# A change to a kernel

A Trainium2 kernel in raw Bass for eight cores. Each change is traced through the code before it is run; then its result is given, and at the end why.

## The inputs

From the reference program:

~~~python
D_MODEL = 1024
BATCH = 8
SEQ = 2048
DEPTH = 4
N_META = 16
EXPAND = 2
D_INNER = EXPAND * D_MODEL
POOL_WINDOWS = (2, 4, 8, 16)
N_POOL_GROUPS = len(POOL_WINDOWS)
POOL_GROUP = D_INNER // N_POOL_GROUPS
GLA_HEADS = 4
GLA_DK_TOTAL = D_INNER // 2
GLA_DK = GLA_DK_TOTAL // GLA_HEADS
GLA_DV = D_INNER // GLA_HEADS
GATE_RANK = 16
GATE_TAU = 16.0
CHUNK = 64
EPS = 1e-6
N_POOL_LAYERS = (DEPTH + 1) // 2
N_GLA_LAYERS = DEPTH // 2
GLA_IN = 2 * GLA_DK_TOTAL + 2 * D_INNER + GATE_RANK
kernel_name = "hybrid_pool_gla_meta_trunk"
def setup_inputs(seed: int = 0) -> dict:
    key = jax.random.key(seed)
    ks = jax.random.split(key, 16)
    f32 = jnp.float32
    nrm = lambda k, shape, s: jax.random.normal(k, shape, f32) * s
    return {
        "x": nrm(ks[0], (BATCH, SEQ, D_MODEL), 1.0),
        "meta": nrm(ks[1], (N_META, D_MODEL), 1.0),
        "final_norm": 1.0 + nrm(ks[2], (D_MODEL,), 0.02),
        "pool_norm": 1.0 + nrm(ks[3], (N_POOL_LAYERS, D_MODEL), 0.02),
        "pool_w_in": nrm(ks[4], (N_POOL_LAYERS, D_MODEL, 2 * D_INNER), D_MODEL ** -0.5),
        "pool_w_grp": nrm(ks[5], (N_POOL_LAYERS, N_POOL_GROUPS, POOL_GROUP, POOL_GROUP), POOL_GROUP ** -0.5),
        "pool_scale": 1.0 + nrm(ks[6], (N_POOL_LAYERS, D_INNER), 0.02),
        "pool_w_out": nrm(ks[7], (N_POOL_LAYERS, D_INNER, D_MODEL), D_INNER ** -0.5),
        "gla_norm": 1.0 + nrm(ks[8], (N_GLA_LAYERS, D_MODEL), 0.02),
        "gla_w_in": nrm(ks[9], (N_GLA_LAYERS, D_MODEL, GLA_IN), D_MODEL ** -0.5),
        "gla_w_gate2": nrm(ks[10], (N_GLA_LAYERS, GATE_RANK, GLA_DK_TOTAL), GATE_RANK ** -0.5),
        "gla_b_gate": nrm(ks[11], (N_GLA_LAYERS, GLA_DK_TOTAL), 0.1),
        "gla_head_norm": 1.0 + nrm(ks[12], (N_GLA_LAYERS, D_INNER), 0.02),
        "gla_w_out": nrm(ks[13], (N_GLA_LAYERS, D_INNER, D_MODEL), D_INNER ** -0.5),
    }
~~~

## The kernel

This version passes the check below. Parts that the changes do not touch are left out, as marked.

~~~python
from contextlib import ExitStack
import heapq
import numpy as np
import concourse.bass as bass
import concourse.mybir as mybir
from concourse.bass_utils import run_bass_kernel_spmd
F32 = mybir.dt.float32
BF16 = mybir.dt.bfloat16
AF = mybir.ActivationFunctionType
ALU = mybir.AluOpType
D = 1024
SEQ = 2048
NMETA = 16
L = SEQ + NMETA
# ... lines 15 to 19 left out
class Buf:
    __slots__ = ("name", "lw", "rd", "psum", "lo", "hi", "phase", "over")
    def __init__(self, name, psum=False, lo=None, hi=None, phase=None):
        self.name = name
        self.lw = None
        self.rd = []
        self.psum = psum
        self.lo, self.hi, self.phase = lo, hi, phase
        self.over = []
class Op:
    __slots__ = ("i", "eng", "fn", "deps", "dur", "tail", "sem", "bytes", "idx", "semval", "done", "prio", "users", "nd", "vc", "start", "lat", "port", "boost")
class Prog:
# ... lines 32 to 40 left out
        deps = {}
# ... lines 42 to 68 left out
        op.deps = deps
# ... lines 70 to 72 left out
        op.eng, op.fn, op.dur, op.tail = eng, fn, dur, tail
# ... lines 74 to 78 left out
    def op(self, eng, fn, reads, writes, dur, tail=150.0, port=False):
        o = self._new(eng, fn, reads, writes, dur, tail)
        o.port = port
        return o
    def dma(self, queue, sem, fn, reads, writes, nbytes, lat=0.0):
        op = self._new(queue, fn, reads, writes, 570.0 if queue == "pool" else 60.0, 0.0)
        op.lat = lat
        op.sem, op.bytes = sem, nbytes
        self.dsems.setdefault(sem, 0)
        return op
    def schedule(self):
# ... lines 90 to 103 left out
        def release(o):
            t = 0.0
            for d in o.deps:
                do = ops[d]
                lat = self.SEM + (self.PE_SLACK if o.eng == "pe" else 0.0)
                if do.eng == o.eng and do.sem is None:
# ... lines 110 to 117 left out
        while left:
# ... lines 119 to 149 left out
            if o.sem is None:
# ... lines 151 to 179 left out
    def place(self):
# ... lines 181 to 183 left out
        for e in ENGS:
            for o in self.order[e]:
                if o.sem is None:
                    cnt[e] += 1
                    o.idx = cnt[e]
        for o in self.seq:
            if o.sem is not None:
# ... lines 191 to 195 left out
        for o in self.seq:
            k = known[o.eng]
            waits = {}
            for d, raw in sorted(o.deps.items(), reverse=True):
                do = ops[d]
                if do.sem is None:
# ... lines 202 to 216 left out
            for key, val in waits.items():
                for d in o.deps:
                    do = ops[d]
                    dk = do.eng if do.sem is None else do.sem
# ... lines 221 to 226 left out
            if o.sem is None:
# ... lines 228 to 231 left out
            self.q[o.eng].append((waits, o))
    def emit(self, nc, E):
# ... lines 234 to 236 left out
        def replay(e, h):
            for waits, o in self.q[e]:
# ... lines 239 to 243 left out
                if o.sem is not None:
# ... lines 245 to 251 left out
        def _(h):
            replay("act", h)
        @block.vector
        def _(h):
            replay("dve", h)
        @block.gpsimd
        def _(h):
            replay("pool", h)
        @block.sync
# ... lines 261 to 269 stand in the diff
            inv[g, t] = float(w) / min(t + 1, w)
    c[:, 256:320] = inv.reshape(1, 64)
    return c
BLOCKS = [([0, 1], 0, 144)] + [([2 * k, 2 * k + 1], 144 + 256 * (k - 1), 256) for k in range(1, 8)] + [([16], 1936, 128)]
NB = len(BLOCKS)
# ... lines 275 to 282 stand in the diff
    return 0 if i == 0 else NMETA + (i - 1) * 128
# ... lines 284 to 288 left out
def build(n_layers=4):
    nc = bass.Bass("TRN2", target_bir_lowering=False, dynamic_dma_scratch_size=4096)
# ... lines 291 to 336 stand in the diff
        ("ke0", 6144, BF16, [128, 2, 256]), ("ke1", 7168, BF16, [128, 2, 256]),
# ... lines 338 to 344 left out
        ("sg1", 24192, F32, [128, 2, 256]), ("gs1", 24192, F32, [128, 2, 256]),
# ... lines 346 to 362 stand in the diff
    for name, lo, dtype, shape in plan:
        size = (2 if dtype == BF16 else 4) * int(np.prod(shape[1:]))
        T[name] = nc.alloc_sbuf_tensor_at(name, shape, dtype, offset=base + lo)
        b = Buf(name, lo=lo, hi=lo + size)
# ... lines 367 to 370 left out
        A[name] = b
    yTT = [nc.alloc_sbuf_tensor_at("yTT%d" % i, [128, 2, 4, 128], BF16, offset=base + 26240 + 2048 * i) for i in range(3)]
    def mm(reads, writes, lst, side=1):
        dur = 0.0
        for o_, l_, r_, st, sp_ in lst:
            dur += max(28.0, (free_n(r_) / 2.4 + 2.5) / side)
        def fn(e):
            ins = None
            for o_, l_, r_, st, sp_ in lst:
                ins = e.matmul(o_, lhsT=l_, rhs=r_, start=st, stop=sp_)
            return ins
        P.op("pe", fn, reads, writes, dur, 170.0)
    def act(reads, writes, out_, in_, func, scale=1.0, bias=0.0, psum=False):
        dur = free_n(in_) / 1.2 + (165.0 if psum else 200.0)
        for v in (scale, bias):
            if not isinstance(v, float):
                dur += 93.0
        kw = {}
        if not (isinstance(bias, float) and bias == 0.0):
            kw["bias"] = bias
        return P.op("act", lambda e: e.activation(out=out_, in_=in_, func=func, scale=scale, **kw), reads, writes, dur, 60.0)
    def dve_dur(n):
        return n / 0.96 + 150.0
    def stt(reads, writes, out_, a, s, b, op0, op1):
        P.op("dve", lambda e: e.scalar_tensor_tensor(out=out_, in0=a, scalar=s, in1=b, op0=op0, op1=op1),
             reads, writes, dve_dur(free_n(out_)) + (0.0 if isinstance(s, float) else 55.0), 40.0, not any(b_.psum for b_ in reads))
    def tt(eng, reads, writes, out_, a, b, op):
        n = free_n(out_)
        P.op(eng, lambda e: e.tensor_tensor(out=out_, in0=a, in1=b, op=op), reads, writes,
             dve_dur(n) if eng == "dve" else n * 1.95 + 180.0, 60.0, not any(b_.psum for b_ in reads))
    def copy(eng, reads, writes, out_, a):
        n = free_n(out_)
        P.op(eng, lambda e: e.tensor_copy(out=out_, in_=a), reads, writes,
             dve_dur(n) if eng == "dve" else n * 1.0 + 190.0, 60.0, eng == "pool")
    def dma(queue, sem, out_, in_, reads, writes, nbytes):
        P.dma(queue, sem, lambda q: q.dma_start(out=out_, in_=in_), reads, writes, nbytes)
    b_tri, b_iw, b_seg, b_kem, b_mtri = Buf("tri"), Buf("iw"), Buf("seg"), Buf("kem"), Buf("mtri")
    b_ones, b_eps, b_nb = Buf("ones"), Buf("eps"), Buf("nb")
# ... lines 409 to 412 left out
    P.op("pool", lambda e: e.memset(seg[:, :].rearrange("p (s m) -> p s m", s=4)[:, :, 0:1], 0.0), [], [b_seg], 200.0)
    def warm(k):
        mm([b_ones], [bank[0]], [(PS[0][:, 0:128], ones[:], ones[:], True, True) for _ in range(k)])
    pscale = lambda j, c: vec[:, 16 * j + c:16 * j + c + 1]
# ... lines 417 to 423 stand in the diff
        if after is not None:
            op.deps[after.i] = True
# ... lines 426 to 437 left out
        for _ in range(min(k, len(pend))):
            pend.pop(0)[1]()
    def load_unit(ui):
        if ui >= len(units):
            return
        li, u = units[ui]
        s = ui % 2
        W = Wt[s]
        if li % 2 == 0:
            if ui == 0:
# ... lines 448 to 453 stand in the diff
                          "Wi%d%d" % (p, q), Wb[s][p][2 * q:2 * q + 2])
# ... lines 455 to 476 left out
    def defer(k, fn):
        later.append([k, fn])
# ... lines 479 to 490 left out
    def proj_bank():
        b = projs[0][rot[0] % len(projs[0])]
        rot[0] += 1
        return b
    orot = [0]
    outs = [(4, 5, 6)]
    def out_bank():
        b = outs[0][orot[0] % len(outs[0])]
        orot[0] += 1
        return b
    statb = [7]
    def fold(ui, part):
        s = ui % 2
        W = Wt[s]
# ... lines 505 to 507 left out
        for mt in (2 * part, 2 * part + 1):
# ... lines 509 to 519 left out
    def fold_later(ui):
# ... lines 521 to 586 stand in the diff
        mm([hnTb[t_] for t_ in tiles] + [b_wglr], [bank[b]],
# ... lines 588 to 619 stand in the diff
            po = PS[b][:, 0:2 * w].rearrange("p (f m) -> p f m", f=2)
# ... lines 621 to 628 stand in the diff
        outs[0] = (4, 5, 6)
        statb[0] = 7
        for gi in range(4):
            ui = ui0 + gi
# ... lines 633 to 635 left out
            W = Wt[s]
            Wc = W[0][:, :].rearrange("p (kc n) -> p kc n", kc=8)
            Wz = W[1][:, :].rearrange("p (k kc n) -> p k kc n", k=2, kc=8)
            Wo = W[2][:, :].rearrange("p (oc n) -> p oc n", oc=4)
            def pool_block(bi, gi=gi, ui=ui, s=s, Wo=Wo, w=w, u=u, Wc=Wc, Wz=Wz):
# ... lines 641 to 659 left out
                def uproj(ks=(0, 1)):
# ... lines 661 to 667 left out
                    for k in ks:
                        b = proj_bank()
                        pu = PS[b][:, 0:2 * n].rearrange("p (f m) -> p f m", f=2)
                        mm(rd + Wb[s][0], [bank[b]],
                           [(pu[:, f, :], Wc[:, kc, (2 * k + f) * 128:(2 * k + f + 1) * 128], hnT[:, kc, c0:c0 + n], kc == 0, kc == 7)
                            for f in range(2) for kc in range(8)])
                        for f in range(2):
                            act([bank[b], b_vec], [A[Un]], U[:, 2 * k + f, 16:16 + n], pu[:, f, :], AF.Copy,
# ... lines 676 to 682 stand in the diff
                            load_unit(ui + 2)
                    e_ = 16 + n
                    steps = {2: [], 4: [("SA", "U", 14, 1), ("SB", "SA", 16, 2)],
# ... lines 686 to 692 left out
                    if w == 2:
                        fin = "SA" if bi % 2 else "SB"
                        tt("pool", [A[Un]], [A[fin]], T[fin][:, :, 16:e_], U[:, :, 15:e_ - 1], U[:, :, 16:e_], ALU.subtract)
                        if bi == 0:
                            P.op("pool", lambda e, fin=fin: e.memset(T[fin][:, :, 16:17], 0.0), [], [A[fin]], 200.0)
                        F = T[fin]
                        stt([A[fin], A[Yn]], [A[Yn]], Y[:, :, 0:n], F[:, :, 16:e_], 0.5, Y[:, :, 0:n], ALU.mult, ALU.mult)
                        defer(LAG[w], finish)
# ... lines 701 to 718 stand in the diff
            parts = [pool_block(bi) for bi in range(NB)]
            for bi, (zproj, uproj, chain) in enumerate(parts):
                if li == 0 and gi == 0:
# ... lines 722 to 751 stand in the diff
                pump(3 if bi > 1 or ui > 0 else 0)
# ... lines 753 to 758 stand in the diff
    def gla_layer(li, ui0):
        j = li // 2
        last = li == n_layers - 1
        steps = [(hd, bi) for hd in range(4) for bi in range(NB)]
        NS = len(steps)
# ... lines 764 to 766 left out
        def offs_of(bi):
# ... lines 768 to 774 stand in the diff
            return s, [W[0][:, 0:2048].rearrange("p (kc n) -> p kc n", kc=8), W[0][:, 2048:4096].rearrange("p (kc n) -> p kc n", kc=8),
                       W[1][:, :].rearrange("p (kc n) -> p kc n", kc=8), W[2][:, :].rearrange("p (kc n) -> p kc n", kc=8),
                       W[3][:, :].rearrange("p (oc n) -> p oc n", oc=4)]
        def gates(k_):
            if k_ >= NS:
                return
            hd, bi = steps[k_]
            tiles, c0, n = BLOCKS[bi]
# ... lines 783 to 839 left out
        def v(k_):
# ... lines 841 to 844 left out
            for t_, o, m in offs_of(bi):
# ... lines 846 to 854 left out
                act([bank[b]], [A[vn]], T[vn][:, :], PS[b][:, :], AF.Copy, psum=True)
        def z(k_):
            hd, bi = steps[k_]
            s, (Wq, Wk, Wv, Wz, Wo) = weights(hd)
# ... lines 859 to 865 stand in the diff
                    gn = "gs%d" % (2 * ((bi + 1) % 2) + k)
                    gs, gsb = T[gn][:, :, :].rearrange("p a b -> p (a b)"), A[gn]
                    act([bank[b]], [gsb], gs, PS[b][:, :], AF.Exp, scale=-1.0, psum=True)
                    act([gsb], [gsb], gs, gs, AF.Ln, bias=1.0)
# ... lines 870 to 872 left out
            sz, b_sz = T["sz%d" % (k_ % 3)], A["sz%d" % (k_ % 3)]
# ... lines 874 to 884 left out
        def att(k_):
            hd, bi = steps[k_]
            tiles, c0, n = BLOCKS[bi]
            par = k_ % 2
            qe, ke, am, b_am = T["qe%d" % par], T["ke%d" % par], T["am%d" % par], A["am%d" % par]
            todo = [x for x in offs_of(bi) if not (last and x[0] == 0)]
            lhs = lambda t_, o, dc: kem[:, dc, :, :].rearrange("p a b -> p (a b)") if t_ == 0 else ke[:, dc, o:o + 128]
# ... lines 892 to 898 stand in the diff
                    tt("dve", [bank[3], b_mk], [b_am], am[:, o:o + m], PS[3][:, o:o + m], mk[:, 0:m], ALU.mult)
        def core(k_, k):
            hd, bi = steps[k_]
            t_, o, m = offs_of(bi)[k]
            par = k_ % 2
            qe, am = T["qe%d" % par], T["am%d" % par]
            b_qe, b_am = A["qe%d" % par], A["am%d" % par]
            sz, b_sz = T["sz%d" % (k_ % 3)], A["sz%d" % (k_ % 3)]
# ... lines 907 to 909 left out
            if tok(bi):
# ... lines 911 to 914 left out
                st, b_st = T["st%d" % k], A["st%d" % k]
                P.op("act", lambda e: e.activation(out=T["sq0"][:], in_=PS[5][:, :], func=AF.Square, accum_out=st[:, 0:1]),
                     [bank[5]], [A["sq0"], b_st], 620.0, 60.0)
                act([b_st, b_eps], [b_st], st[:, 0:1], st[:, 0:1], AF.Ln, scale=1.0 / 512, bias=epsc[:, 0:1])
                act([b_st], [b_st], st[:, 0:1], st[:, 0:1], AF.Exp, scale=-0.5)
                gn = "gs%d" % (2 * ((bi + 1) % 2) + k)
# ... lines 921 to 926 stand in the diff
                po = PS[5][:, 0:4 * m].rearrange("p (f m) -> p f m", f=4)
                lst = []
                sn = ["Sb%d%d" % ((t_ + 1) % 2, dc) for dc in range(2)]
                for ec in range(4):
                    lst.append((po[:, ec, :], vb[:, ec * 128:(ec + 1) * 128], am[:, o:o + m], True, t_ == 0))
                    if t_ > 0:
                        for dc in range(2):
                            lst.append((po[:, ec, :], T[sn[dc]][:, ec * 128:(ec + 1) * 128], qe[:, dc, o:o + m], False, dc == 1))
# ... lines 935 to 947 stand in the diff
            if t_ == NT - 1:
# ... lines 949 to 966 left out
        def scale(k_):
            hd, bi = steps[k_]
            if tok(bi):
                return
            tiles, c0, n = BLOCKS[bi]
# ... lines 972 to 985 stand in the diff
        slot()
# ... lines 987 to 992 left out
        for k_, (hd, bi) in enumerate(steps):
# ... lines 994 to 996 left out
            if bi == 0:
                s = ui % 2
                for q in range(4):
                    wo = Wt[s][3][:, 1024 * q:1024 * q + 1024]
                    P.op("dve", lambda e, wo=wo, q=q, hd=hd: e.tensor_scalar(out=wo, in0=wo, scalar1=hnorm(j, hd * 4 + q), scalar2=None, op0=ALU.mult),
# ... lines 1002 to 1009 stand in the diff
            slot()
# ... lines 1011 to 1019 left out
            defer(1, lambda k_=k_: scale(k_))
            def finish(k_=k_, hd=hd, bi=bi, ui=ui):
                s, (Wq, Wk, Wv, Wz, Wo) = weights(hd)
# ... lines 1023 to 1039 stand in the diff
                fold_later(ui + 1)
            if bi == NB - 1:
                assert not pend
# ... lines 1043 to 1055 stand in the diff
    for _ in range(40):
        slot()
    P.schedule()
# ... lines 1059 to 1062 left out
    for o in P.ops:
        if o.sem is not None and o.sem.startswith("out"):
# ... lines 1065 to 1073 left out
def prep_inputs(x, meta, final_norm, pool_norm, pool_w_in, pool_w_grp, pool_scale, pool_w_out,
# ... lines 1075 to 1080 left out
    for li in range(4):
        j = li // 2
        for gi in range(4):
            W = wp[4 * li + gi]
# ... lines 1085 to 1103 left out
    wglrp = np.zeros((2, 128, 8, 32), np.float32)
    wg2p = np.zeros((2, 128, 1024), np.float32)
    for j in range(2):
        vecp[:, 16 * j:16 * j + 16] = pool_scale[j].reshape(16, 128).T
        vecp[:, 32 + 16 * j:48 + 16 * j] = gla_head_norm[j].reshape(16, 128).T
        vecp[:, 64 + 8 * j:72 + 8 * j] = gla_b_gate[j].reshape(8, 128).T
        wglrp[j, :, :, 0:16] = gla_w_in[j][:, 6144:6160].reshape(8, 128, 16).transpose(1, 0, 2)
        for q in range(4):
# ... lines 1112 to 1131 stand in the diff
                             gla_norm, gla_w_in, gla_w_gate2, gla_b_gate, gla_head_norm, gla_w_out)
    if _n_layers not in _NC_CACHE:
# ... lines 1134 to 1138 left out
~~~

## The check

Each version is built for the chip and then run in the instruction-level simulator with its race detector on. The run must end, and the outputs must be finite and agree with the reference within bounds. A version can fail by a data race, a semaphore race, a deadlock, NaN or inf, wrong values, a read of memory that it has not written, or a refusal by the build. The simulator fills memory that was never written with NaN and refuses most reads of bytes that still belong to an earlier tile. The race detector takes semaphore waits and drains, with what follows from them, as order. Queue order serves between TensorE's matmuls and transposes, except in the row-tile case below; on another engine it does not order a compute instruction's write after an earlier compute instruction's read, whatever the distance. It also counts as data races, when nothing orders them, two engines on one PSUM bank and 32-partition quadrant, reads included; two matmuls from different row tiles of one tiling mode into one bank and quadrant; and two Pool instructions in which different Q7 cores both read or both write the same 16 partitions, the cores being counted from each operand's start partition. A wait on an engine's compute instruction covers its earlier compute instructions. Most reads of SBUF or PSUM bytes last written under another tensor's name are refused, padding included.

## Change 1, to the kernel above

~~~diff
--- before.py
+++ after.py
@@ -261,9 +261,10 @@
         def _(h):
             replay("sp", h)
 def host_consts():
-    c = np.zeros((128, 512), np.float32)
+    c = np.zeros((128, 384), np.float32)
     c[:, 320:336] = np.tile(np.concatenate([np.triu(np.ones((16, 16), np.float32)), np.zeros((16, 16), np.float32)]), (4, 1))
-    c[:, 0:128] = c[:, 128:256] = np.triu(np.ones((128, 128), np.float32))
+    c[:, 0:128] = np.triu(np.ones((128, 128), np.float32))
+    c[:, 128:256] = np.eye(128, dtype=np.float32)
     inv = np.ones((4, 16), np.float32)
     for g, w in enumerate(WINS):
         for t in range(16):
@@ -275,8 +276,7 @@
 BOOST = 8000.0
 LAZY = 4
 LZ = (1,)
-FT = NB - 2
-FB = NB - 2
+PEN = (1, 2, 3)
 GROUPS = (1, 3, 2, 0)
 LAG = {2: 2, 4: 2, 8: 4, 16: 4}
 def tile_col0(i):
@@ -291,46 +291,46 @@
     dt = lambda name, shape: nc.dram_tensor(name, shape, F32, kind="ExternalInput").ap()
     x = dt("x", [128, 8 * L])
     gainT = dt("gainT", [128, 40])
+    gainR = dt("gainR", [5, 1024])
     wpack = dt("wpack", [16, 128, 16384])
     vecp = dt("vecp", [128, 80])
     wglrp = dt("wglrp", [2, 128, 8 * 32])
     wg2p = dt("wg2p", [2, 128, 1024])
-    cst = dt("cst", [128, 512])
+    cst = dt("cst", [128, 384])
     out = nc.dram_tensor("out", [128, 8 * SEQ], F32, kind="ExternalOutput").ap()
     P = Prog()
     es = ExitStack()
     E = es.enter_context
     sb = lambda name, shape, dtype: E(nc.sbuf_tensor(name, shape, dtype))
     hS = sb("h", [128, 8 * L], F32)
-    hB = [hS[:, 8 * c0:8 * (c0 + n)].rearrange("p (k n) -> p k n", k=8) for _, c0, n in BLOCKS]
+    h0 = hS[:, 0:8 * BLOCKS[0][2]].rearrange("p (k n) -> p k n", k=8)
+    hT = [None] + [hS[:, 8 * c0:8 * (c0 + n)].rearrange("p (k n) -> p k n", n=D) for _, c0, n in BLOCKS[1:]]
     hnT = sb("hnT", [128, 8, L], BF16)
     Wt = [[sb("W%d%d" % (s, p), [128, 4096], BF16) for p in range(4)] for s in range(2)]
-    tri = sb("tri", [128, 256], BF16)
+    tri = sb("tri", [128, 128], BF16)
     seg = sb("seg", [128, 512], BF16)
     kem = sb("kem", [128, 2, 4, 32], BF16)
     mtri = sb("mtri", [128, 16], BF16)
     ones = sb("ones", [128, 128], BF16)
-    invw = sb("invw", [128, 64], F32)
+    invw = sb("invw", [128, 48], F32)
     vec = sb("vec", [128, 80], F32)
     nbias = sb("nbias", [128, 16], F32)
     gT = sb("gT", [128, 40], F32)
     epsc = sb("epsc", [128, 1], F32)
+    nst = sb("nst", [128, 2], F32)
     Wglr = sb("Wglr", [128, 8, 32], BF16)
     wg2 = sb("wg2", [128, 512], BF16)
     glrT = sb("glrT", [128, L], BF16)
-    sqA = sb("sqA", [128, 4, 256], F32)
-    sqh_ = [sb("sqh%d" % i, [128, 256], BF16) for i in range(2)]
-    sql_ = [sb("sql%d" % i, [128, 256], BF16) for i in range(2)]
+    gB = sb("gB", [128, D], F32)
     PS = [E(nc.psum_tensor("ps%d" % i, [128, 512], F32)) for i in range(8)]
     bank = [Buf("bank%d" % i, psum=True) for i in range(8)]
-    hb = [Buf("h%d" % i) for i in range(NB)]
+    hb = [[Buf("h%d%d" % (i, k)) for k in range(max(1, BLOCKS[i][2] // 128))] for i in range(NB)]
     hnTb = [Buf("hnT%d" % i) for i in range(NT)]
     Wb = [[[Buf("W%d%d%d" % (s, p, q)) for q in range(4)] for p in range(4)] for s in range(2)]
     b_vec, b_gT = Buf("vec"), Buf("gT")
     b_glrT = [Buf("glrT%d" % i) for i in range(NB)]
     b_wglr, b_wg2 = Buf("wglr"), [Buf("wg2a"), Buf("wg2b")]
-    b_sqA = Buf("sqA")
-    b_sqh_, b_sql_ = [Buf("sqh0"), Buf("sqh1")], [Buf("sql0"), Buf("sql1")]
+    b_gB, b_nst = Buf("gB"), [Buf("nst0"), Buf("nst1")]
     plan = [
         ("Eq", 0, F32, [128, 2, 256]), ("Ek", 2048, F32, [128, 2, 256]),
         ("qe0", 4096, BF16, [128, 2, 256]), ("qe1", 5120, BF16, [128, 2, 256]),
@@ -346,17 +346,19 @@
         ("Y0", 26240, BF16, [128, 4, 256]), ("sz0", 26240, BF16, [128, 4, 256]),
         ("Y1", 28288, BF16, [128, 4, 256]), ("sz1", 28288, BF16, [128, 4, 256]),
         ("Y2", 30336, BF16, [128, 4, 256]), ("sz2", 30336, BF16, [128, 4, 256]),
-        ("U1", 32384, F32, [128, 4, 272]), ("onesf", 0, F32, [128, 128]), ("sqT", 22144, F32, [128, 8, 128]), ("yt", 32384, F32, [128, 4, 256]),
+        ("U1", 32384, F32, [128, 4, 272]), ("onesf", 0, F32, [128, 128]), ("grow", 512, F32, [128, 1024]), ("idn", 4608, BF16, [128, 128]), ("hn2", 5120, BF16, [128, 1024]), ("hn3", 7168, BF16, [128, 1024]), ("yt", 32384, F32, [128, 4, 256]),
         ("SA", 36736, F32, [128, 4, 272]), ("o2", 36736, BF16, [128, 4, 128]), ("o2s", 37760, F32, [128, 2, 128]),
-        ("rs", 38784, F32, [128, 256]), ("os", 39808, BF16, [128, 256]), ("am0", 40320, BF16, [128, 256]),
-        ("am1", 41088, BF16, [128, 256]),
+        ("rs", 38784, F32, [128, 144]), ("os", 39360, BF16, [128, 144]), ("am0", 39648, BF16, [128, 256]),
+        ("am1", 40160, BF16, [128, 256]),
         ("gs2", 32384, F32, [128, 2, 256]), ("gs3", 34432, F32, [128, 2, 256]),
         ("sq0", 36736, BF16, [128, 512]), ("y0", 37760, BF16, [128, 512]), ("y1", 38784, BF16, [128, 512]),
-        ("st0", 40832, F32, [128, 1]), ("st1", 40864, F32, [128, 1]),
+        ("st0", 40672, F32, [128, 1]), ("st1", 40704, F32, [128, 1]),
         ("yT00", 26240, BF16, [128, 4, 128]), ("yT01", 27264, BF16, [128, 4, 128]), ("yT10", 28288, BF16, [128, 4, 128]),
-        ("yT11", 29312, BF16, [128, 4, 128]), ("yT20", 30336, BF16, [128, 4, 128]), ("yT21", 31360, BF16, [128, 4, 128]), ("Sb10", 41600, BF16, [128, 512]), ("Sb11", 42624, BF16, [128, 512]),
+        ("yT11", 29312, BF16, [128, 4, 128]), ("yT20", 30336, BF16, [128, 4, 128]), ("yT21", 31360, BF16, [128, 4, 128]), ("Sb10", 41664, BF16, [128, 512]), ("Sb11", 42688, BF16, [128, 512]),
+        ("hn0", 43712, BF16, [128, 1024]), ("hn1", 45760, BF16, [128, 1024]),
+        ("sqA", 43712, F32, [128, 4, 144]), ("sqh", 41088, BF16, [128, 144]), ("sql", 41376, BF16, [128, 144]),
     ]
-    ARENA = 43648
+    ARENA = 47808
     arena = sb("arena", [128, ARENA // 4], F32)
     base = nc.sbuf_base - ARENA
     A, T = {}, {}
@@ -417,7 +419,7 @@
     hnorm = lambda j, c: vec[:, 32 + 16 * j + c:32 + 16 * j + c + 1]
     def load_x(bi):
         tiles, c0, n = BLOCKS[bi]
-        dma("pool", "x%d" % bi, hS[:, 8 * c0:8 * (c0 + n)], x[:, 8 * c0:8 * (c0 + n)], [], [hb[bi]], 128 * 8 * n * 4)
+        dma("pool", "x%d" % bi, hS[:, 8 * c0:8 * (c0 + n)], x[:, 8 * c0:8 * (c0 + n)], [], hb[bi], 128 * 8 * n * 4)
     units = [(li, u) for li in range(n_layers) for u in range(4)]
     def wload(ui, p, c0, c1, dst, name, bufs, after=None):
         op = P.dma("pool", name, lambda q: q.dma_start(out=dst, in_=wpack[ui][:, c0:c1]), [], bufs, 128 * (c1 - c0) * 4)
@@ -448,6 +450,7 @@
                 wg_at[ui] = (Wt[1][2][:, 2048:4096], Wb[1][2][2:4])
                 load_x(0)
                 load_x(1)
+                dma("pool", "cst5", T["idn"][:], cst[:, 128:256], [], [A["idn"]], 65536)
                 wload(ui, 2, 0, 2048, wg_at[ui][0], "Wg", Wb[1][2][2:4])
                 def piece(p, q):
                     wload(ui, p, 4096 * p + 2048 * q, 4096 * p + 2048 * q + 2048, W[p][:, 2048 * q:2048 * q + 2048],
@@ -521,66 +524,72 @@
         if ui < len(units) and units[ui][0] % 2 == 0:
             for part in range(4):
                 defer(part + 1, lambda part=part: fold(ui, part))
-    def norm1(bi, eng="pool", after=None, direct=False):
-        tiles, c0, n = BLOCKS[bi]
-        hts = [hnTb[t_] for t_ in tiles]
+    def norm1(eng="pool"):
+        n = BLOCKS[0][2]
+        hts = [hnTb[0], hnTb[1]]
         m = n // 2
-        sqh, sql, b_sqh, b_sql = sqh_[bi % 2], sql_[bi % 2], b_sqh_[bi % 2], b_sql_[bi % 2]
-        hf = hnT[:, :, c0:c0 + n].bitcast(F32).rearrange("p (k a) m -> p k a m", a=2)
-        qa = sqA[:, :, 0:n].rearrange("p k (a m) -> p k a m", a=2)
-        if direct and bi == NB - 1:
-            act([hb[bi]], [A["sqT"]], T["sqT"][:], hB[bi][:, :, :], AF.Square)
-            return
-        op = act([hb[bi]], [b_sqA], sqA[:, :, 0:n], hB[bi][:, 0:4, :], AF.Square)
-        if after is not None:
-            op.deps[after.i] = True
-        act([hb[bi]], hts, hf, hB[bi][:, 4:8, :].rearrange("p k (a m) -> p k a m", a=2), AF.Square)
-        if direct:
-            return
-        tt(eng, [b_sqA] + hts, hts, hf, qa, hf, ALU.add)
+        sqA, sqh, sql = T["sqA"], T["sqh"], T["sql"]
+        hf = hnT[:, :, 0:n].bitcast(F32).rearrange("p (k a) m -> p k a m", a=2)
+        qa = sqA[:, :, :].rearrange("p k (a m) -> p k a m", a=2)
+        act(hb[0], [A["sqA"]], sqA[:, :, :], h0[:, 0:4, :], AF.Square)
+        act(hb[0], hts, hf, h0[:, 4:8, :].rearrange("p k (a m) -> p k a m", a=2), AF.Square)
+        tt(eng, [A["sqA"]] + hts, hts, hf, qa, hf, ALU.add)
         tt(eng, hts, hts, hf[:, 0:2], hf[:, 0:2], hf[:, 2:4], ALU.add)
         tt(eng, hts, hts, hf[:, 0], hf[:, 0], hf[:, 1], ALU.add)
-        sh, sl = [t_[:, 0:n].rearrange("p (a m) -> p a m", a=2) for t_ in (sqh, sql)]
-        act(hts, [b_sqh], sh, hf[:, 0], AF.Copy)
-        tt(eng, hts + [b_sqh], [b_sql], sl, hf[:, 0], sh, ALU.subtract)
-    halves = {bi: [Buf("fin0"), Buf("fin1")] for bi in (NB - 2, NB - 1)}
-    def norm2(li, bi):
-        tiles, c0, n = BLOCKS[bi]
-        hts = [hnTb[t_] for t_ in tiles]
-        k_ = bi % 2
-        sqh, sql, b_sqh, b_sql = sqh_[k_], sql_[k_], b_sqh_[k_], b_sql_[k_]
+        sh, sl = [t_[:, :].rearrange("p (a m) -> p a m", a=2) for t_ in (sqh, sql)]
+        act(hts, [A["sqh"]], sh, hf[:, 0], AF.Copy)
+        tt(eng, hts + [A["sqh"]], [A["sql"]], sl, hf[:, 0], sh, ALU.subtract)
+    def norm2(nl):
+        n = BLOCKS[0][2]
+        hts = [hnTb[0], hnTb[1]]
+        sqh, sql = T["sqh"], T["sql"]
         sbk = proj_bank() if statb[0] is None else statb[0]
-        if li == n_layers and bi >= FB:
-            hf = hnT[:, :, c0:c0 + n].bitcast(F32).rearrange("p (k a) m -> p k a m", a=2)
-            onesf = T["onesf"]
-            if bi == NB - 1:
-                mm([A["sqT"], A["onesf"]], [bank[sbk]], [(PS[sbk][:, 0:n], onesf[:], T["sqT"][:, k, :], k == 0, k == 7) for k in range(8)], 0.25)
-            else:
-                mm([b_sqA, A["onesf"]] + hts, [bank[sbk]], [(PS[sbk][:, 0:n], onesf[:], sqA[:, k, 0:n], k == 0, False) for k in range(4)]
-                   + [(PS[sbk][:, 0:n].rearrange("p (a m) -> p a m", a=2), onesf[:], hf[:, k], False, k == 3) for k in range(4)], 0.25)
-        else:
-            mm([b_sqh, b_sql, b_ones], [bank[sbk]], [(PS[sbk][:, 0:n], ones[:], sqh[:, 0:n], True, False),
-                                                     (PS[sbk][:, 0:n], ones[:], sql[:, 0:n], False, True)])
+        mm([A["sqh"], A["sql"], b_ones], [bank[sbk]], [(PS[sbk][:, 0:n], ones[:], sqh[:, 0:n], True, False),
+                                                       (PS[sbk][:, 0:n], ones[:], sql[:, 0:n], False, True)])
         r = PS[sbk][:, 0:n]
         b_rb = bank[sbk]
         act([b_rb, b_eps], [b_rb], r, r, AF.Ln, scale=1.0 / D, bias=epsc[:, 0:1], psum=True)
         act([b_rb], [b_rb], r, r, AF.Exp, scale=-0.5, psum=True)
-        if li < n_layers:
-            for kc in range(8):
-                stt([hb[bi], b_rb, b_gT], hts, hnT[:, kc, c0:c0 + n], hB[bi][:, kc, :], gT[:, li * 8 + kc:li * 8 + kc + 1], r,
-                    ALU.mult, ALU.mult)
-        else:
-            a0 = max(c0, NMETA)
-            o0 = a0 - c0
-            for kc in range(8):
-                stt([hb[bi], b_rb, b_gT], [halves[bi][kc // 4] if bi >= FT else hb[bi]], hB[bi][:, kc, o0:n], hB[bi][:, kc, o0:n], gT[:, 32 + kc:33 + kc], r[:, o0:n],
-                    ALU.mult, ALU.mult)
-                if bi >= FT and kc % 4 == 3:
-                    dma("sp", "out%d%d" % (bi, kc // 4), out[:, 8 * (a0 - NMETA):8 * (c0 + n - NMETA)].rearrange("p (k n) -> p k n", k=8)[:, kc - 3:kc + 1, :],
-                        hB[bi][:, kc - 3:kc + 1, o0:n], [halves[bi][kc // 4]], [], 128 * 4 * n * 4)
-            ov = out[:, 8 * (a0 - NMETA):8 * (c0 + n - NMETA)].rearrange("p (k n) -> p k n", k=8)
-            if bi < FT:
-                dma("sp", "out%d" % (bi % 4), ov, hB[bi][:, :, o0:n], [hb[bi]], [], 128 * 8 * n * 4)
+        o0 = 0 if nl < 4 else NMETA
+        for kc in range(8):
+            o_ = hnT[:, kc, 0:n] if nl < 4 else h0[:, kc, o0:n]
+            stt(hb[0] + [b_rb, b_gT], hts if nl < 4 else hb[0], o_, h0[:, kc, o0:n], gT[:, nl * 8 + kc:nl * 8 + kc + 1], r[:, o0:n],
+                ALU.mult, ALU.mult)
+        if nl == 4:
+            dma("sp", "out0", out[:, 0:8 * (n - NMETA)].rearrange("p (k n) -> p k n", k=8), h0[:, :, o0:n], hb[0], [], 128 * 8 * (n - NMETA) * 4)
+    nrot = [0]
+    def norm_t(nl, bi):
+        tiles, c0, n = BLOCKS[bi]
+        for k, t_ in enumerate(tiles):
+            i = nrot[0]
+            nrot[0] += 1
+            hname = "hn%d" % (i % (4 if nl == 0 else 2))
+            hn, b_hn, st, b_st = T[hname], A[hname], nst[:, i % 2:i % 2 + 1], b_nst[i % 2]
+            hk, b_hk = hT[bi][:, k, :], hb[bi][k]
+            P.op("act", lambda e, hn=hn, hk=hk, st=st: e.activation(out=hn[:, :], in_=hk, func=AF.Square, accum_out=st[:, 0:1]),
+                 [b_hk], [b_hn, b_st], 1250.0, 60.0)
+            act([b_st, b_eps], [b_st], st[:, 0:1], st[:, 0:1], AF.Ln, scale=1.0 / D, bias=epsc[:, 0:1])
+            act([b_st], [b_st], st[:, 0:1], st[:, 0:1], AF.Exp, scale=-0.5)
+            if nl == 4:
+                stt([b_hk, b_st, b_gB], [b_hk], hk, hk, st[:, 0:1], gB[:, :], ALU.mult, ALU.mult)
+                dma("sp", "out%d" % (1 + i % 4), out[:, D * (t_ - 1):D * t_], hk, [b_hk], [], 128 * D * 4)
+                continue
+            stt([b_hk, b_st, b_gB], [b_hn], hn[:, :], hk, st[:, 0:1], gB[:, :], ALU.mult, ALU.mult)
+            c = c0 + 128 * k
+            if nl == 0 and bi in PEN:
+                for g in range(2):
+                    b = out_bank()
+                    mm([b_hn, A["idn"]], [bank[b]],
+                       [(PS[b][:, 128 * q:128 * q + 128], hn[:, 512 * g + 128 * q:512 * g + 128 * q + 128], T["idn"][:, :], True, True) for q in range(4)])
+                    src = PS[b][:, :].rearrange("p (q m) -> p q m", q=4)
+                    if g:
+                        act([bank[b]], [hnTb[t_]], hnT[:, 4 * g:4 * g + 4, c:c + 128], src, AF.Copy, psum=True)
+                    else:
+                        copy("dve", [bank[b]], [hnTb[t_]], hnT[:, 4 * g:4 * g + 4, c:c + 128], src)
+            else:
+                P.dma("sp", hname, lambda q, hn=hn, c=c: q.dma_start_transpose(out=hnT[:, :, c:c + 128], in_=hn[:, :]), [b_hn], [hnTb[t_]], 400000, 200.0)
+    def gain_load(nl):
+        dma("sp", "gB", gB[:, :], gainR[nl:nl + 1, :].to_broadcast([128, D]), [], [b_gB], 128 * D * 4)
     def glr_block(bi):
         tiles, c0, n = BLOCKS[bi]
         b = proj_bank() if statb[0] is None else statb[0]
@@ -588,32 +597,35 @@
            [(PS[b][32 * q:32 * q + 32, 0:n], Wglr[:, 2 * q + e_, :], hnT[:, 2 * q + e_, c0:c0 + n], e_ == 0, e_ == 1)
             for e_ in range(2) for q in range(4)], 2)
         act([bank[b]], [b_glrT[bi]], glrT[:, c0:c0 + n], PS[b][:, 0:n], AF.Copy, psum=True)
-    def lazy(li, step, second):
-        bi = LAZY + step - second
-        if li - 1 not in LZ or not LAZY <= bi < NB:
-            return
-        if second:
-            norm2(li, bi)
-        else:
-            norm1(bi)
+    def lazy(li, step):
+        bi = LAZY + step
+        if li - 1 in LZ and bi < NB:
+            norm_t(li, bi)
     def after_block(li, bi):
         if li in LZ and bi >= LAZY:
             return
-        norm1(bi, "pool", None, li == n_layers - 1 and bi >= FB)
-        def rest():
-            norm2(li + 1 if li + 1 < n_layers else 4, bi)
-            if li + 1 < n_layers and (li + 1) % 2 == 1:
-                defer(2, lambda: glr_block(bi))
-        defer(3, rest)
+        nl = li + 1 if li + 1 < n_layers else 4
+        gated = nl < n_layers and nl % 2 == 1
+        if bi == 0:
+            norm1()
+            def rest():
+                norm2(nl)
+                if gated:
+                    defer(2, lambda: glr_block(bi))
+            defer(3, rest)
+        else:
+            norm_t(nl, bi)
+            if gated:
+                defer(4, lambda: glr_block(bi))
     def gla_consts(j):
-        dma("pool", "wglr", Wglr[:, :, :], wglrp[j].rearrange("p (kc n) -> p kc n", kc=8), [hb[NB - 1]], [b_wglr], 128 * 8 * 32 * 4)
+        dma("pool", "wglr", Wglr[:, :, :], wglrp[j].rearrange("p (kc n) -> p kc n", kc=8), hb[NB - 1], [b_wglr], 128 * 8 * 32 * 4)
         for hd in range(2):
             load_wg2(j, hd)
     def load_wg2(j, hd):
         k = hd % 2
         dma("pool", "wg2%d" % k, wg2[:, k * 256:(k + 1) * 256], wg2p[j][:, hd * 256:(hd + 1) * 256], [b_wglr], [b_wg2[k]], 128 * 1024)
-    def resid(bi, Wo, wb, y, yb, lo):
-        tiles, c0, n = BLOCKS[bi]
+    def resid(Wo, wb, y, yb, lo):
+        n = BLOCKS[0][2]
         w = n - lo
         for g in range(4):
             b = out_bank()
@@ -621,8 +633,15 @@
             mm(yb + wb, [bank[b]],
                [(po[:, f, :], Wo[:, kc, (2 * g + f) * 128:(2 * g + f + 1) * 128], y(kc), kc == 0, kc == 3)
                 for f in range(2) for kc in range(4)])
-            hh = hB[bi][:, 2 * g:2 * g + 2, lo:n]
-            tt("dve", [bank[b], hb[bi]], [hb[bi]], hh, hh, po, ALU.add)
+            hh = h0[:, 2 * g:2 * g + 2, lo:n]
+            tt("dve", [bank[b]] + hb[0], hb[0], hh, hh, po, ALU.add)
+    def resid_t(bi, Wo, wb, y, yb):
+        for k in range(len(BLOCKS[bi][0])):
+            for g in range(2):
+                b = out_bank()
+                mm(yb[k] + wb, [bank[b]], [(PS[b][:, :], y(kc, k), Wo[:, kc, 512 * g:512 * g + 512], kc == 0, kc == 3) for kc in range(4)])
+                hh = hT[bi][:, k, 512 * g:512 * g + 512]
+                tt("dve", [bank[b], hb[bi][k]], [hb[bi][k]], hh, hh, PS[b][:, :], ALU.add)
     def pool_layer(li, ui0):
         j = li // 2
         projs[0] = (0, 1, 2, 3)
@@ -676,7 +695,10 @@
                                 scale=pscale(j, u * 4 + 2 * k + f), psum=True)
                 def chain():
                     def finish():
-                        resid(bi, Wo, Wb[s][2], lambda kc: Y[:, kc, 0:n], [A[Yn]], 0)
+                        if bi == 0:
+                            resid(Wo, Wb[s][2], lambda kc: Y[:, kc, 0:n], [A[Yn]], 0)
+                        else:
+                            resid_t(bi, Wo, Wb[s][2], lambda kc, k: Y[:, kc, 128 * k:128 * k + 128], [[A[Yn]]] * 2)
                         if gi == 3:
                             after_block(li, bi)
                         if bi == NB - 1:
@@ -701,18 +723,17 @@
                         return
                     F = T[fin]
                     if bi == 0:
-                        iw = invw[:, u * 16:u * 16 + 16].unsqueeze(1).to_broadcast([128, 4, 16])
+                        iw = invw[:, u * 16 - 16:u * 16].unsqueeze(1).to_broadcast([128, 4, 16])
                         tt("dve", [A[fin], b_iw], [A[fin]], F[:, :, 16:32], F[:, :, 16:32], iw, ALU.mult)
                     stt([A[fin], A[Un]], [A[fin]], F[:, :, 16:e_], F[:, :, 16:e_], 1.0 / w, U[:, :, 16:e_], ALU.mult, ALU.subtract)
                     tt("dve", [A[fin], A[Yn]], [A[Yn]], Y[:, :, 0:n], F[:, :, 16:e_], Y[:, :, 0:n], ALU.mult)
                     defer(LAG[w], finish)
                 return zproj, uproj, chain
             if li == 0 and gi == 0:
-                norm1(0, "dve")
-                norm2(0, 0)
+                norm1("dve")
+                norm2(0)
                 warm(130)
-                norm1(1, "dve")
-                norm2(0, 1)
+                norm_t(0, 1)
                 for part in range(4):
                     fold(0, part)
             assert not [x for x in pend if x[0] == ui]
@@ -722,30 +743,26 @@
                     if bi == 0:
                         uproj()
                         P.boost = BOOST
-                        norm1(2, "dve")
+                        norm_t(0, 2)
                         P.boost = 0.0
                         slot()
                         parts[1][1]()
                         P.boost = BOOST
-                        norm2(0, 2)
-                        norm1(3)
+                        norm_t(0, 3)
                         P.boost = 0.0
                         zproj()
                     else:
                         if bi > 1:
                             uproj()
-                            if bi + 1 < NB:
-                                norm2(0, bi + 1)
                             if bi + 2 < NB:
-                                norm1(bi + 2)
+                                norm_t(0, bi + 2)
                             slot()
                         zproj()
                 else:
                     zproj()
                     slot()
                     if gi == 0:
-                        lazy(li, bi, 1)
-                        lazy(li, bi, 0)
+                        lazy(li, bi)
                     uproj()
                 slot()
                 chain()
@@ -753,6 +770,8 @@
                 if bi == 4:
                     assert len([x for x in pend if x[0] == ui + 1]) <= 4 or units[ui + 1][0] % 2
                     fold_later(ui + 1)
+                if gi == 1 and bi == 0:
+                    gain_load(li + 1)
                 if gi == 1 and bi == 0 and li + 1 < n_layers:
                     gla_consts((li + 1) // 2)
     kds = [[[Buf("kd%d%d%d" % (p_, dc, i_)) for i_ in range(2)] for dc in range(2)] for p_ in range(2)]
@@ -768,7 +787,7 @@
             tiles, c0, n = BLOCKS[bi]
             return [(t_, tile_col0(t_) - c0, NMETA if t_ == 0 else 128) for t_ in tiles]
         def tok(bi):
-            return BLOCKS[bi][2] == 256
+            return bi > 0
         def weights(hd):
             s = (ui0 + hd) % 2
             W = Wt[s]
@@ -859,7 +878,7 @@
             tiles, c0, n = BLOCKS[bi]
             rd = [hnTb[t_] for t_ in tiles]
             if tok(bi):
-                for k in range(2):
+                for k in range(len(tiles)):
                     b = proj_bank()
                     o = 128 * k
                     mm(rd + Wb[s][2], [bank[b]], [(PS[b][:, :], hnT[:, kc, c0 + o:c0 + o + 128], Wz[:, kc, :], kc == 0, kc == 7) for kc in range(8)])
@@ -892,7 +911,8 @@
             mm([A["ke%d" % par], A["qe%d" % par]] + ([b_kem] if bi == 0 else []), [bank[3]],
                [(PS[3][:, o:o + m], lhs(t_, o, dc), qe[:, dc, o:o + m], dc == 0, dc == 1) for t_, o, m in todo for dc in range(2)])
             if n == 256:
-                tt("dve", [bank[3], b_tri], [b_am], am[:, 0:n], PS[3][:, 0:n], tri[:, 0:n], ALU.mult)
+                tt("dve", [bank[3], b_tri], [b_am], am[:, 0:n].rearrange("p (t m) -> p t m", t=2), PS[3][:, 0:n].rearrange("p (t m) -> p t m", t=2),
+                   tri[:, :].unsqueeze(1).to_broadcast([128, 2, 128]), ALU.mult)
             else:
                 for t_, o, m in todo:
                     mk, b_mk = (mtri, b_mtri) if t_ == 0 else (tri, b_tri)
@@ -921,6 +941,11 @@
                 y, b_y = T["y%d" % k], A["y%d" % k]
                 stt([bank[5], b_st, A[gn]], [b_y], y[:, :], PS[5][:, :], st[:, 0:1], T[gn][:, :, :].rearrange("p a b -> p (a b)"), ALU.mult, ALU.mult)
                 yn = "yT%d%d" % (k_ % 3, k)
+                if last and k_ == NS - 1:
+                    b = proj_bank()
+                    mm([b_y, A["idn"]], [bank[b]], [(PS[b][:, 128 * q:128 * q + 128], y[:, 128 * q:128 * q + 128], T["idn"][:, :], True, True) for q in range(4)])
+                    act([bank[b]], [A[yn]], yTT[k_ % 3][:, k, :, :], PS[b][:, :].rearrange("p (q m) -> p q m", q=4), AF.Copy, psum=True)
+                    return
                 P.dma("sp", yn, lambda q: q.dma_start_transpose(out=yTT[k_ % 3][:, k, :, :], in_=y[:, :]), [b_y], [A[yn]], 131072, 200.0)
                 return
             if not (last and t_ == 0):
@@ -935,13 +960,8 @@
                 mm([A[vn], b_am, b_qe] + ([A[x] for x in sn] if t_ > 0 else []), [bank[5]], lst)
                 act([bank[5]], [A["o2"]], o2[:, :, 0:m], po, AF.Square, psum=True)
                 tt("dve", [bank[5], b_sz], [A["yt"]], yt[:, :, o:o + m], po, sz[:, :, o:o + m], ALU.mult)
-                if not (last and hd == 3 and bi >= FT):
-                    tt("pool", [A["o2"]], [A["o2s"]], o2s[:, :, 0:m], o2[:, 0:2, 0:m], o2[:, 2:4, 0:m], ALU.add)
-                    tt("pool", [A["o2s"]], [A["os"]], os[:, o:o + m], o2s[:, 0, 0:m], o2s[:, 1, 0:m], ALU.add)
-        def rowsum(k_, k):
-            hd, bi = steps[k_]
-            t_, o, m = offs_of(bi)[k]
-            mm([A["o2"], b_ones], [bank[3]], [(PS[3][:, o:o + m], ones[:], T["o2"][:, ec, 0:m], ec == 0, ec == 3) for ec in range(4)])
+                tt("pool", [A["o2"]], [A["o2s"]], o2s[:, :, 0:m], o2[:, 0:2, 0:m], o2[:, 2:4, 0:m], ALU.add)
+                tt("pool", [A["o2s"]], [A["os"]], os[:, o:o + m], o2s[:, 0, 0:m], o2s[:, 1, 0:m], ALU.add)
         def kv(k_, k):
             hd, bi = steps[k_]
             t_, o, m = offs_of(bi)[k]
@@ -972,14 +992,10 @@
             lo = NMETA if last and bi == 0 else 0
             sz, b_sz = T["sz%d" % (k_ % 3)], A["sz%d" % (k_ % 3)]
             yt, os, rs = T["yt"], T["os"], T["rs"]
-            direct = last and hd == 3 and bi >= FT
-            if direct:
-                rowsum(k_, len(tiles) - 1)
-            else:
-                mm([A["os"], b_ones], [bank[3]], [(PS[3][:, lo:n], ones[:], os[:, lo:n], True, True)])
+            mm([A["os"], b_ones], [bank[3]], [(PS[3][:, lo:n], ones[:], os[:, lo:n], True, True)])
             act([bank[3], b_eps], [A["rs"]], rs[:, lo:n], PS[3][:, lo:n], AF.Ln, scale=1.0 / 512, bias=epsc[:, 0:1], psum=True)
             act([A["rs"]], [A["rs"]], rs[:, lo:n], rs[:, lo:n], AF.Exp, scale=-0.5)
-            tt("dve" if direct and bi == NB - 1 else "pool", [A["yt"], A["rs"]], [b_sz], sz[:, :, lo:n], yt[:, :, lo:n],
+            tt("pool", [A["yt"], A["rs"]], [b_sz], sz[:, :, lo:n], yt[:, :, lo:n],
                rs[:, lo:n].unsqueeze(1).to_broadcast([128, 4, n - lo]), ALU.mult)
         gates(0)
         qk(0, 0)
@@ -1002,8 +1018,7 @@
                          [Wb[s][3][q], b_vec], [Wb[s][3][q]], 450.0, 40.0)
             slot()
             if hd == 0:
-                lazy(li, bi, 1)
-                lazy(li, bi, 0)
+                lazy(li, bi)
             att(k_)
             v(k_)
             kv(k_, 0)
@@ -1023,17 +1038,19 @@
                 n = BLOCKS[bi][2]
                 lo = NMETA if last and bi == 0 else 0
                 if tok(bi):
-                    resid(bi, Wo, Wb[s][3], lambda kc: yTT[k_ % 3][:, :, kc, :], [A["yT%d0" % (k_ % 3)], A["yT%d1" % (k_ % 3)]], 0)
+                    resid_t(bi, Wo, Wb[s][3], lambda kc, k: yTT[k_ % 3][:, k, kc, :], [[A["yT%d%d" % (k_ % 3, k)]] for k in range(2)])
                 else:
                     sz = T["sz%d" % (k_ % 3)]
-                    resid(bi, Wo, Wb[s][3], lambda kc: sz[:, kc, lo:n], [A["sz%d" % (k_ % 3)]], lo)
+                    resid(Wo, Wb[s][3], lambda kc: sz[:, kc, lo:n], [A["sz%d" % (k_ % 3)]], lo)
                 if hd == 3:
                     after_block(li, bi)
                 if bi == NB - 1:
                     load_unit(ui + 2)
             defer(4 if tok(bi) else 2, finish)
-            if last and k_ == NS - 1:
-                P.op("dve", lambda e: e.memset(T["onesf"][:], 1.0), [], [A["onesf"]], 150.0)
+            if hd == 1 and bi == 4:
+                gain_load(li + 1)
+            if last and k_ == NS - 2:
+                dma("pool", "cst5", T["idn"][:], cst[:, 128:256], [], [A["idn"]], 65536)
             pump(2)
             if bi == 4:
                 assert len([x for x in pend if x[0] == ui + 1]) <= 8
@@ -1043,13 +1060,18 @@
     P.op("act", lambda e: e.activation(out=epsc[:], in_=epsc[:], func=AF.Copy), [b_eps], [b_eps], 100.0)
     dma("sp", "gT", gT[:], gainT[:, :], [], [b_gT], 20480)
     dma("sp", "vec", vec[:], vecp[:, :], [], [b_vec], 40960)
-    dma("sp", "cst3", invw[:], cst[:, 256:320], [], [b_iw], 32768)
+    dma("sp", "cst3", invw[:], cst[:, 272:320], [], [b_iw], 24576)
+    dma("sp", "grow", T["grow"][0:1, :], gainR[0:1, :], [], [A["grow"]], 4096)
+    P.op("dve", lambda e: e.memset(T["onesf"][0:1, :], 1.0), [], [A["onesf"]], 150.0)
+    for g in range(2):
+        mm([A["onesf"], A["grow"]], [bank[4 + g]], [(PS[4 + g][:, :], T["onesf"][0:1, :], T["grow"][0:1, 512 * g:512 * g + 512], True, True)], 0.25)
+        copy("dve", [bank[4 + g]], [b_gB], gB[:, 512 * g:512 * g + 512], PS[4 + g][:, :])
     warm(140)
     load_unit(0)
-    dma("pool", "cst2", tri[:], cst[:, 0:256], [hb[NB - 1]], [b_tri], 131072)
-    dma("pool", "cst4", mtri[:], cst[:, 320:336], [hb[NB - 1]], [b_mtri], 8192)
+    dma("pool", "cst2", tri[:], cst[:, 0:128], hb[NB - 1], [b_tri], 65536)
+    dma("pool", "cst4", mtri[:], cst[:, 320:336], hb[NB - 1], [b_mtri], 8192)
     P.op("dve", lambda e: e.tensor_scalar(out=nbias[:], in0=vec[:, 64:80], scalar1=-1.0, scalar2=None, op0=ALU.mult),
-         [b_vec, hb[3]], [b_nb], 100.0)
+         [b_vec] + hb[3], [b_nb], 100.0)
     load_unit(1)
     for li in range(n_layers):
         (pool_layer if li % 2 == 0 else gla_layer)(li, 4 * li)
@@ -1112,20 +1134,21 @@
             wg2p[j, 32 * q:32 * q + 16] = gla_w_gate2[j]
     norms = [f(pool_norm)[0], f(gla_norm)[0], f(pool_norm)[1], f(gla_norm)[1], f(final_norm).reshape(-1)]
     gainT = np.concatenate([g.reshape(8, 128).T for g in norms], axis=1)
-    shared = {"gainT": np.ascontiguousarray(gainT), "cst": host_consts(),
+    shared = {"gainT": np.ascontiguousarray(gainT), "gainR": np.ascontiguousarray(np.stack([g.reshape(-1) for g in norms])), "cst": host_consts(),
               "wpack": wp, "vecp": vecp, "wglrp": wglrp.reshape(2, 128, 256), "wg2p": wg2p}
     xs, mt = f(x), f(meta)
     xr = []
     for b in range(xs.shape[0]):
-        full = np.concatenate([mt, xs[b]], axis=0).T.reshape(8, 128, L).transpose(1, 0, 2)
-        xr.append(np.ascontiguousarray(np.concatenate([full[:, :, c0:c0 + n].reshape(128, 8 * n) for _, c0, n in BLOCKS], axis=1)))
+        full = np.concatenate([mt, xs[b]], axis=0)
+        parts = [full[0:BLOCKS[0][2]].T.reshape(8, 128, -1).transpose(1, 0, 2).reshape(128, -1)]
+        parts += [full[c0:c0 + n].reshape(n // 128, 128, D).transpose(1, 0, 2).reshape(128, -1) for _, c0, n in BLOCKS[1:]]
+        xr.append(np.ascontiguousarray(np.concatenate(parts, axis=1)))
     return shared, xr
 def tokens_of(o):
-    parts = []
-    for _, c0, n in BLOCKS:
-        a, b = max(c0, NMETA) - NMETA, c0 + n - NMETA
-        parts.append(o[:, 8 * a:8 * b].reshape(128, 8, b - a))
-    return np.concatenate(parts, axis=2).transpose(2, 1, 0).reshape(SEQ, D)
+    n0 = BLOCKS[0][2] - NMETA
+    first = o[:, 0:8 * n0].reshape(128, 8, n0).transpose(2, 1, 0).reshape(n0, D)
+    rest = o[:, 8 * n0:].reshape(128, -1, D).transpose(1, 0, 2).reshape(SEQ - n0, D)
+    return np.concatenate([first, rest], axis=0)
 def kernel(x, meta, final_norm, pool_norm, pool_w_in, pool_w_grp, pool_scale, pool_w_out,
            gla_norm, gla_w_in, gla_w_gate2, gla_b_gate, gla_head_norm, gla_w_out, _n_layers=4, _cores=8):
     shared, xr = prep_inputs(x, meta, final_norm, pool_norm, pool_w_in, pool_w_grp, pool_scale, pool_w_out,
~~~

### Trace

**Step 1, hunks in order.**
- `host_consts`: cst shrinks 512→384 columns; 128:256 becomes identity.
- `FT`, `FB` go; `PEN` is new.
- Allocations: `gainR`, `gB`, `nst` added; `tri`, `invw` halved/trimmed; `sqA`, `sqh_`, `sql_` leave; `h0`/`hT` views; `hb` becomes lists.
- Arena plan: `grow`, `idn`, `hn0`–`hn3`, `sqA`, `sqh`, `sql` added; `rs`, `os`, `am`, `st`, `Sb1x` moved.
- `load_x`, `load_unit`: list of bufs; identity DMA `cst5`.
- `norm1`/`norm2` serve block 0; `norm_t`, `gain_load` serve blocks 1–8.
- `lazy`, `after_block`, `resid`, `resid_t`: token-major residual.
- Pool layer: new calls, `invw` index, `gain_load`.
- GLA: `tok` is `bi > 0`; mask broadcast; last tile transposed on TensorE; `rowsum` gone.
- Prologue: gain row broadcast by matmul. Host packing and `tokens_of`.

**Step 2, SBUF total.** In bytes per partition: h 66048, hnT 33024, W 65536, tri 256, seg 1024, kem 512, mtri 32, ones 256, invw 192, vec 320, nbias 64, gT 160, epsc and nst at most 32 each, Wglr 512, wg2 1024, glrT 4128, gB 4096, arena 47808. The sum is 225056. The Trainium skill's SBUF page gives 229376 active bytes, and the kernel asks for a 4096-byte scratch, leaving 225280. The margin is 224 bytes. Any constants the builder reserves itself are not printed; on what is printed, it fits.

**Step 3, arena neighbours.** `rs` 38784–39360, `os` –39648, `am0` –40160, `am1` –40672, `st0` 40672, `st1` 40704, `sqh` 41088–41376, `sql` –41664, `Sb10` –42688, `Sb11` –43712, `hn0` –45760, `hn1` –47808 = `ARENA`. SA ends at 41088. New overlap: `y1` 38784–39808 now covers `os` and the first 160 bytes of `am0`. Is `am0` read after `y1` lands on it? For even k_ on a 256-column block, `core(k_,0)` reads columns 0–127, `core(k_,1)` reads columns 128–255 (bytes 39904 up), then writes `y1`. The later read lies past 39808. The next `am0` writer is `att(k_+2)`. For `os`, `defer(1, lambda k_=k_: scale(k_))` runs at the next `slot()`, which stands before the next step's `att`, so before its `y1`. The overlap-list lines 367–370 are left out, but `gs2`/`yt` and `y0`/`o2s` already share bytes within this layer, so `over` has to serve such pairs. The exact core calls lie in 1011–1019, unseen.

**Step 4, identity lifetime.** `idn` is 4608–4864, inside `qe0` (4096–5120). First load: in `load_unit(0)`, before `norm_t(0, 1)`; `grow` ends at 4608, so no clash. Pool names at 338–344 are partly unseen, so the absence of a pool tensor there is not shown. Second load: after step k_=34, par 0. Step 35 uses `qe1`, and `qk` returns for 36, so `qe0` has no later writer. Its users are in the dependency record; the read at `last and k_ == NS - 1` is after the DMA in program order.

**Step 5, gain row.** Prologue: `onesf[0:1]` is memset and only `[0:1]` read; `grow[0:1]` is loaded and only `[0:1]` read. A K=1 fp32 product gives [128,512] in banks 4 and 5, copied into `gB`. Is `gB` replaced too early? Layer 0 uses row 0 for blocks 1–8 in gi 0; row 1 arrives at gi 1. Layer 1 loads row 2 at hd 1, bi 4, used by blocks 1–3 at hd 3 and lazily for 4–8 in layer 2 gi 0; row 3 comes at layer 2 gi 1. Row 4 comes at layer 3 hd 1. Each row outlives its uses, and the write names `b_gB`.

**Step 6, `norm_t`.** Trip i=0 (bi 1, k 0): Square into `hn0` with fp32 sum in `nst[:,0:1]`, Ln, Exp, then `stt` rewrites all 1024 columns of `hn0`. All inputs are SBUF at partition 0. In `PEN`, four products per bank are each `start=True` on disjoint columns; the PSUM page says clearing bits leaves data alone, and none accumulates afterwards. A mid trip, bi 4 (i=6, `hn2`), goes by DMA to `hnT[:, :, c:c+128]`. Alignment: row pitch 4128 = 32·129, first column 144 gives 288 = 32·9, tile step 256. All are 32-byte multiples, as the DMA page asks, and the dtype is 2-byte. Last trip bi 8: one tile, c=1936, bytes 3872 = 32·121. Feature index kc·128+p matches `hnT`.

**Step 7, transpose streams and semaphores.** Both transposes printed here are issued on `"sp"`, hence one stream. Can a semaphore `hn0` be met by mixed DMAs? The second DMA from `hn0` follows a rewrite of `hn0`, which must wait for the first DMA's read to complete. The increments are therefore separated. The `out1`–`out4` semaphores repeat, but no printed operation waits on an intermediate count; the final wait is left out.

**Step 8, block 0.** `sqA` [128,4,144] views as [4,2,72], equal to `hf`. `sqh`/`sql` sit on no other printed arena tensor, so they survive the three-slot delay to `norm2`. For nl 4, `o0`=16 and out covers 8·128 columns.

**Step 9, residual and shapes.** `resid_t` multiplies [128 features,128 tokens] by [128,512], four kc steps, one bank; `hh` is [128,512]. For block 8 only k=0 runs. `tok(8)` now true: `z` loops `len(tiles)`=1 and writes `gs2`, `core` reads 2·(9%2)+0 = `gs2`. The last tile's product fills `yTT[2][:,0]`, the same tensor that `finish` reads.

**Step 10, program order of producers.** Is glr for block 8 late? Layer 0 gi 3 is u=0, w=2, LAG 2, then `defer(4, ...)`: slot 6 counted from the chain. Even at one slot per GLA step, that is before step 7. Lazy block 8 is normed at pool step 4, by then eight slots beyond the GLA end, past the delay of 4.

**Step 11, counts and host.** `invw[:, u*16-16:u*16]` for u=1..3 gives 0–48, and w=2 returns earlier. `Buf` lists replace singles in each printed use; unseen lines may name `hb`. Does the later `load_unit` (4 slots, not 2) trip the `assert` lines on `pend`? The piece count is in 455–476, unseen; the unit-0 pieces number eight and two are pumped per GLA step, so they likely drain. `tokens_of` takes 15 tiles of 1024 after column 1024, matching D·(t_-1).

**Step 12, weighing.** No printed line carries a failure. The riskiest new access is `y1` over `am0`, closed by the reads starting at byte 39904 in `core(k_,1)`. Residual risks are the 224-byte margin, the strided transpose destination and unseen arena lines. The forecast is that it should pass.

Verdict before the run: it passes the check (chance of passing: 74 in 100).

### Result

The version passed the check.

## Why change 1 passed

A near version read memory that it had not written, or went out of bounds:

~~~text
RuntimeError: Attempt to read data for sbuf tensor sqh_107 (id: 97) accessed memory that's potentially conflicting with
  - hn1_105 (line 367, 
~~~

From that version to this one (the hunks that bear on the fault; 5 others are left out):

~~~diff
--- before.py
+++ after.py
@@ -349,15 +349,15 @@
         ("U1", 32384, F32, [128, 4, 272]), ("onesf", 0, F32, [128, 128]), ("grow", 512, F32, [128, 1024]), ("idn", 4608, BF16, [128, 128]), ("hn2", 5120, BF16, [128, 1024]), ("hn3", 7168, BF16, [128, 1024]), ("yt", 32384, F32, [128, 4, 256]),
         ("SA", 36736, F32, [128, 4, 272]), ("o2", 36736, BF16, [128, 4, 128]), ("o2s", 37760, F32, [128, 2, 128]),
-        ("rs", 38784, F32, [128, 256]), ("os", 39808, BF16, [128, 256]), ("am0", 40320, BF16, [128, 256]),
-        ("am1", 41088, BF16, [128, 256]),
+        ("rs", 38784, F32, [128, 144]), ("os", 39360, BF16, [128, 144]), ("am0", 39648, BF16, [128, 256]),
+        ("am1", 40160, BF16, [128, 256]),
         ("gs2", 32384, F32, [128, 2, 256]), ("gs3", 34432, F32, [128, 2, 256]),
         ("sq0", 36736, BF16, [128, 512]), ("y0", 37760, BF16, [128, 512]), ("y1", 38784, BF16, [128, 512]),
-        ("st0", 40832, F32, [128, 1]), ("st1", 40864, F32, [128, 1]),
+        ("st0", 40672, F32, [128, 1]), ("st1", 40704, F32, [128, 1]),
         ("yT00", 26240, BF16, [128, 4, 128]), ("yT01", 27264, BF16, [128, 4, 128]), ("yT10", 28288, BF16, [128, 4, 128]),
-        ("yT11", 29312, BF16, [128, 4, 128]), ("yT20", 30336, BF16, [128, 4, 128]), ("yT21", 31360, BF16, [128, 4, 128]), ("Sb10", 41600, BF16, [128, 512]), ("Sb11", 42624, BF16, [128, 512]),
-        ("hn0", 43648, BF16, [128, 1024]), ("hn1", 45696, BF16, [128, 1024]),
-        ("sqA", 43648, F32, [128, 4, 144]), ("sqh", 45952, BF16, [128, 144]), ("sql", 46240, BF16, [128, 144]),
+        ("yT11", 29312, BF16, [128, 4, 128]), ("yT20", 30336, BF16, [128, 4, 128]), ("yT21", 31360, BF16, [128, 4, 128]), ("Sb10", 41664, BF16, [128, 512]), ("Sb11", 42688, BF16, [128, 512]),
+        ("hn0", 43712, BF16, [128, 1024]), ("hn1", 45760, BF16, [128, 1024]),
+        ("sqA", 43712, F32, [128, 4, 144]), ("sqh", 41088, BF16, [128, 144]), ("sql", 41376, BF16, [128, 144]),
     ]
-    ARENA = 47744
+    ARENA = 47808
     arena = sb("arena", [128, ARENA // 4], F32)
     base = nc.sbuf_base - ARENA
~~~

The easiest place to break is the wait between `norm1` and `norm2`. For block 0, `after_block` calls `norm1()`, which fills `sqh` and `sql`, and `defer(3, rest)` leaves `norm2(nl)` to read them three slots later. In a pool layer's last group, one block takes two slots, so block 1's `norm_t` comes first in program order and its two tiles fill both `hn0` and `hn1`.

In the near version `sqh` lay at 45952–46240, inside `hn1` (45696–47744), and `sql` did too. Block 1's write replaced the held sums before `norm2` read them. The message names that pair, `sqh` read against `hn1`. Overlap dependencies can order such accesses but cannot save a value that the program order itself overwrites.

Here `("sqh", 41088, ...)` and `("sql", 41376, ...)` take 41088–41664, between the end of `SA` at 41088 and `Sb10` at 41664. No printed tensor shares them.

`sqA` (43712–46016) still lies over `hn0` and `hn1`, but its last use is the first add inside `norm1`, so nothing has to survive the delay.

The deciding rule, from the check and the message: in the simulator, most reads of bytes last written under another tensor's name are refused.

On a chip. No chip run of this version is shown, and a pass in the simulator leaves that open.

The trace in hindsight. The forecast was right. Step 8 decided it: "`sqh`/`sql` sit on no other printed arena tensor, so they survive the three-slot delay". It left out that `sqA` overlaps `hn0` and `hn1`, which is harmless.

Step 10 is false in "eight slots beyond the GLA end": before `lazy` at `bi` 4 come four full blocks of two slots and one more, nine. The delay of 4 is still passed. Step 1 is false in listing `rs` among the moved tensors: it keeps offset 38784 and only shrinks from 256 to 144 columns.

Steps 3, 4 and 11 rested partly on left-out lines; "unit-0 pieces number eight" is a guess, and false: unit 0 has four `piece` loads, which go straight through `wload` and are never pumped. The pass settles the fit, the asserts and, for the simulator, `y1` over `am0`, the identity inside `qe0` and the strided transpose destination.

To carry over. When scratch moves into an overlaid arena, check each value held across a deferred step against every overlapping tensor written before the deferred read in program order; dependency tracking does not restore overwritten bytes.
